# A change to a kernel

A Trainium2 kernel in raw Bass. Each change is traced through the code before it is run; then its result is given, and at the end why.

## The inputs

From the reference program:

~~~python
D_MODEL = 1024
BATCH = 1
SEQ = 512
DEPTH = 4
N_MIXERS = 3
EXPAND = 2
D_INNER = EXPAND * D_MODEL
POOL_WINDOWS = (2, 4, 8, 16)
N_POOL_GROUPS = len(POOL_WINDOWS)
POOL_GROUP = D_INNER // N_POOL_GROUPS
CONV_WIDTH = 3
N_HEADS = 16
QK_NOPE_DIM = 128
QK_ROPE_DIM = 64
V_HEAD_DIM = D_INNER // N_HEADS
Q_LORA_RANK = 384
KV_LORA_RANK = 256
MLA_IN_DIM = Q_LORA_RANK + KV_LORA_RANK + QK_ROPE_DIM + D_INNER
ATTN_SCALE = (QK_NOPE_DIM + QK_ROPE_DIM) ** -0.5
ROPE_BASE = 10000.0
Q_BLOCK = 128
NORM_EPS = 1e-6
MAX_POS_OFFSET = 1024
N_POOL = (DEPTH + 2) // 3
N_CONV = (DEPTH + 1) // 3
N_MLA = DEPTH // 3
DEPTH_2 = 1
HEAD_DIM = 64
SWA_HEADS = 4
SWA_KV_HEADS = 2
SWA_WINDOW = 128
SWA_BLOCK = 128
MOBA_HEADS = 4
MOBA_BLOCK = 256
MOBA_TOPK = 3
MOBA_QCHUNK = 64
DN_HEADS = 4
DN_HEAD_DIM = 128
DN_CONV = 4
DN_CHUNK = 64
D_FF = 2816
FFN_CONV = 3
NEG_INF = -1e30
SWA_Q = SWA_HEADS * HEAD_DIM
SWA_KV = SWA_KV_HEADS * HEAD_DIM
MOBA_W = MOBA_HEADS * HEAD_DIM
def setup_inputs(seed=0):
    out = dict(first_inputs(seed))
    for name, value in second_inputs(seed + 1).items():
        if name != "x":
            out[name + "_2"] = value
    return out
def setup_inputs(seed=0):
    import zlib
    import numpy as np
    out = dict(_drawn_inputs(seed))
    spreads = {}
    factors = {'mla_norm': 8.0,
     'mla_q_norm': 8.0,
     'mla_kv_norm': 8.0,
     'swa_sinks_2': 64.0,
     'ffn_conv_b_2': 3.436}
    for name, (base, spread) in spreads.items():
        noise = np.random.default_rng([zlib.crc32(name.encode()), seed]).standard_normal(out[name].shape)
        drawn = base * np.exp(spread * noise) if base else spread * noise
        out[name] = __import__('jax').numpy.asarray(drawn.astype(out[name].dtype))
    for name, factor in factors.items():
        out[name] = (out[name] * factor).astype(out[name].dtype)
    return out
~~~

## The kernel

This version passes the check below. Parts that the changes do not touch are left out, as marked.

~~~python
import concourse.bass as bass
import concourse.mybir as mybir
from contextlib import ExitStack
F32 = mybir.dt.float32
F32R = mybir.dt.float32r
I32 = mybir.dt.int32
ALU = mybir.AluOpType
ACT = mybir.ActivationFunctionType
AX = mybir.AxisListType
P = 128
S = 512
D = 1024
# ... lines 13 to 24 left out
LEVELS = 6
CHUNK = 64
SLOPES = [2.0 ** -(i + 1) for i in range(8)]
SLOPES_SWA, SLOPES_MOBA = SLOPES[0::2], SLOPES[1::2]
# ... lines 29 to 32 left out
PARAMS = {}
# ... lines 34 to 55 left out
class Count:
# ... lines 57 to 64 left out
        self.i, self.per, self.first = i, per, self.n
    def leave(self, times):
        assert self.n == self.first + self.per, (self.n, self.first, self.per)
        self.n, self.i = self.first + self.per * times, None
# ... lines 69 to 72 left out
        self.made = 0
    def next(self, name):
        assert self.names[self.made] == name, (self.names[self.made], name)
        self.made += 1
        return self.made
    def __getitem__(self, name):
        return self.value[name]
def mixer_order():
    order = [("dve", "ydt"), ("act", "tanh"), ("pe", "colsum"), ("act", "e1"), ("act", "ln"), ("act", "nega"),
             ("act", "sqrt"), ("dve", "beta"), ("dve", "g"), ("dve", "rc"), ("pe", "rnt"), ("dve", "rn"),
# ... lines 83 to 97 stand in the diff
    slot = 0
    for c in range(8):
        order += [("pe", ("nv", c)), ("act", ("vn", c)), ("pe", ("o", c)), ("act", ("oc", c))]
        if c < 7:
            order += [("pe", ("su", c)), ("dve", ("st", c))]
        for _ in range(4 if c < 7 else 4 + 3):
            if slot < n_blocks:
                order += [("pe", ("s", slot)), ("dve", ("mx", slot)), ("act", ("ex", slot))]
            if 1 <= slot <= n_blocks:
                order += [("dve", ("nr", slot - 1))]
            if 2 <= slot <= n_blocks + 1:
                order += [("pe", ("t", slot - 2)), ("act", ("pc", slot - 2))]
            if slot >= 3:
                order += [("pe", ("pv", slot - 3))]
                if (slot - 3) % 8 == 7:
                    order += [("act", ("mc", (slot - 3) // 8))]
# ... lines 114 to 137 left out
    per["pool1"] = per["pool0"]
    return sum(per[p] for p in phases) + RING
def program(nc, x_in, stream, params_in, consts_in, consts2_in, pos_in, out, phases):
    ctx = ExitStack()
    with ctx:
        def sb(name, shape, dt=F32, on=ctx):
            return on.enter_context(nc.sbuf_tensor(name, shape, dt))
        def sem(name):
# ... lines 146 to 158 stand in the diff
        w_stage = sb("w_stage", [P, RING, S])
        w_hi = sb("w_hi", [P, RING, S], F32R)
        w_lo = sb("w_lo", [P, RING, S], F32R)
        params = sb("params_sb", [P, NPARAMS])
        consts = sb("consts_sb", [P, NCONSTS])
        ones = sb("ones", [P, P])
        rstd = sb("rstd", [P, S])
        std = sb("std", [P, S])
# ... lines 167 to 204 left out
        vt = sb("vt", [P, 2, S], F32, over)
# ... lines 206 to 218 left out
        kf = sb("kf", [P, 4, S], F32, over)
        qf = sb("qf", [P, 4, S], F32, over)
        vf = sb("vf", [P, 4, S], F32, over)
        zc = sb("zc", [P, 4, S], F32, over)
        cpad = sb("cpad", [P, 4 + S], F32, over)
        rows = sb("rows", [P, S], F32, over)
# ... lines 225 to 229 left out
        xt = sb("xt", [P, 4, 4, P], F32, over)
# ... lines 231 to 233 left out
        vbeta = sb("vbeta", [P, 4, 4, P], F32, over)
        kdec = sb("kdec", [P, 4, 4, P], F32, over)
# ... lines 236 to 239 left out
        cy = sb("cy", [P, 2, S], F32, over)
        cols = sb("cols", [P, 4, 68], F32, over)
        rc = sb("rc", [P, 32], F32, over)
        ceg = sb("ceg", [P, 4, 4], F32, over)
        cbe = sb("cbe", [P, 4, 4], F32, over)
        ckd = sb("ckd", [P, 4, 4], F32, over)
        absy, rn = cy[:, 0, :], cy[:, 1, :]
        egl = sb("egl", [P, 4, 8], F32, over)
# ... lines 248 to 254 stand in the diff
        aux = ctx.enter_context(nc.psum_tensor("aux", [P, 4, S], F32))
        loaded = [sem("loaded0"), sem("loaded1")]
        set_up = sem("set_up")
        x_loaded = [sem(f"x_loaded{h}") for h in range(4)]
        stored = sem("stored")
        stage_free = sem("stage_free")
        hi_done = sem("hi_done")
        slot_free = sem("slot_free")
# ... lines 263 to 298 left out
        mix_pe, mix_dve, mix_act = sem("mix_pe"), sem("mix_dve"), sem("mix_act")
        order = mixer_order()
        PE_STEP, DVE_STEP, ACT_STEP = (Steps([name for eng, name in order if eng == e]) for e in ("pe", "dve", "act"))
        def banks(i):
            return proj[:, i, :] if i < BANKS else aux[:, i - BANKS, :]
        def blocks_of(ap):
            return ap.rearrange("p (b k) -> p b k", k=P)
# ... lines 306 to 312 stand in the diff
            return tile, qb, half, first * P, (qb + 1 - first) * P
        block = ctx.enter_context(nc.Block())
        def par(name, f):
            at = f + PARAMS[name]
            return params[:, bass.ds(at, 1)]
        def con(name, n=1, at=0):
            return consts[:, CONSTS[name] + at:CONSTS[name] + at + n]
# ... lines 320 to 346 left out
        def _(pool):
            pool.memset(ones[:, :], 1.0).then_inc(stage_free, RING)
            def lo(i, s):
                pool.wait_ge(hi_done, i * RING + (s + 1))
                pool.tensor_tensor(w_lo[:, s, :], w_stage[:, s, :], w_hi[:, s, :].bitcast(F32),
                                   ALU.subtract).then_inc(stage_free, 1)
# ... lines 353 to 358 left out
        def _(pe):
# ... lines 360 to 362 left out
            def products(bank, blocks, rhs, first_wait=None, hold=False):
# ... lines 364 to 368 left out
                for b in range(blocks):
# ... lines 370 to 374 left out
                    cols = slice(b % 4 * P, b % 4 * P + P)
# ... lines 376 to 378 left out
                    mm = pe.matmul(o, w_lo[:, slot, cols], hi, start=False, stop=(b == blocks - 1))
                    if (b % 4 == 3 or b == blocks - 1) and not hold:
                        mm.then_inc(slot_free, 1)
# ... lines 382 to 406 left out
            def latent_attention():
# ... lines 408 to 421 left out
                pe.matmul(aux[:, 2, :], con("fold", P), tk[:, :], start=True, stop=True).then_inc(extra_done, 1)
                pe.wait_ge(lat_done, 5)
                of_lat = lambda first: (lambda k: (lat_h[:, first + k, :], lat_l[:, first + k, :]))
                def kv_tokens():
                    pe.wait_ge(taken, tile.now(1))
                    bank, slot = tile.n % BANKS, unit.n % RING
                    for blk in range(4):
                        toks = slice(blk * P, blk * P + P)
                        o = proj[:, bank, toks]
                        for k in range(2):
                            cols = slice((2 + k) * P, (3 + k) * P)
                            pe.matmul(o, lat_h[:, 3 + k, toks], w_hi[:, slot, cols], start=(k == 0), stop=False)
                            pe.matmul(o, lat_l[:, 3 + k, toks], w_hi[:, slot, cols], start=False, stop=False)
                            mm = pe.matmul(o, lat_h[:, 3 + k, toks], w_lo[:, slot, cols], start=False, stop=(k == 1))
                    mm.then_inc(slot_free, 1)
# ... lines 437 to 449 left out
                def turn(qb):
# ... lines 451 to 453 left out
                    at = qb * (qb + 1) // 2
                    for kb in range(qb + 1):
                        mm = pe.transpose(aux[:, 3, kb * P:kb * P + P], pr[:, at + kb, :], con("ident", P))
                    mm.then_inc(turned, 1)
                def head(b, nxt, z):
# ... lines 459 to 470 left out
                    if z:
                        pe.wait_ge(og_done, heads.now())
# ... lines 473 to 480 left out
                    for qb in range(4):
                        for kb in range(qb + 1):
                            mm = pe.matmul(aux[:, 0, qb * P:qb * P + P], vt[:, b, kb * P:kb * P + P],
                                           pt[:, qb * (qb + 1) // 2 + kb, :], start=(kb == 0), stop=(kb == qb))
                    mm.then_inc(heads_done, 1)
                    heads.up()
                def first_scores(b):
                    pe.wait_ge(taken, tile.now() + BANKS)
                    scores(b, 0)
                    scores(b, 1)
                ex, tr, z_tiles, heads = Count(), Count(), Count(), Count()
                q_up(); q_up(); k_up(); kv_tokens()
                first_scores(0)
                with Rolled(pe, 7, {unit: 8, tile: 8, ex: 8, tr: 8, z_tiles: 1, heads: 2}):
                    head(0, True, False)
# ... lines 496 to 502 stand in the diff
                def spread_row(h, b, rows_of, n, row):
                    return pe.matmul(head_bank(h, b), consts[0:n, CONSTS["ident"] + row:CONSTS["ident"] + row + 1]
                                     .broadcast_to([n, P]), rows_of[0:n, :], start=True, stop=True)
                def per_block(h, b, stationary, moving, turn=False):
                    for blk in range(4):
                        o = blocks_of(head_bank(h, b))[:, blk, :]
                        if turn:
                            mm = pe.transpose(o, moving(blk), con("ident", P))
# ... lines 511 to 555 stand in the diff
            def small_columns():
                pe.wait_ge(heads_in, 24)
                pe.wait_ge(taken, tile.now() + BANKS)
                for blk in range(4):
                    for i in range(8):
                        c = blk * 8 + i
                        mm = pe.matmul(banks(0)[:, c:c + 1], squares8[:, i, blk * P:blk * P + P], ones[:, 0:1],
                                       start=True, stop=True)
                mm.then_inc(mix_pe, 1)
                PE_STEP.next("colsum")
                pe.wait_ge(mix_dve, DVE_STEP["rc"])
                for blk in range(4):
                    mm = pe.transpose(banks(1)[0:8, blk * P:blk * P + P], rc[:, blk * 8:blk * 8 + 8], con("ident", P))
                mm.then_inc(mix_pe, 1)
                PE_STEP.next("rnt")
                for blk in range(4):
                    mm = pe.transpose(banks(2)[:, blk * 68:blk * 68 + 68], rows[0:68, blk * P:blk * P + P],
                                      consts[0:68, CONSTS["ident"]:CONSTS["ident"] + 68])
                mm.then_inc(mix_pe, 1)
                PE_STEP.next("rowt")
                pe.wait_ge(mix_dve, DVE_STEP["cd"])
            def chunk(c):
                blk, r = c // 2, CHUNK * (c % 2)
                toks = slice(c * CHUNK, c * CHUNK + CHUNK)
                if c == 0:
                    pe.wait_ge(mix_act, ACT_STEP["avc", 3])
                else:
                    pe.wait_ge(mix_dve, DVE_STEP["st", c - 1])
                    pe.wait_ge(mix_act, ACT_STEP["oc", c - 1])
                for h in range(4):
                    o = banks(0)[r:r + CHUNK, h * P:h * P + P]
                    mm = pe.matmul(o, xt[:, h, blk, r:r + CHUNK], vbeta[:, h, blk, :], start=(h == 0), stop=(c == 0),
                                   skip_group_check=True)
                    if c:
                        mm = pe.matmul(o, vf[:, h, toks], state[:, h, :], start=False, stop=True,
                                       skip_group_check=True)
                mm.then_inc(mix_pe, 1)
# ... lines 593 to 597 left out
                pe.wait_ge(mix_act, ACT_STEP["vn", c])
                for h in range(4):
                    mm = pe.matmul(banks(2)[:, h * CHUNK:h * CHUNK + CHUNK], vnew[r:r + CHUNK, h * P:h * P + P],
                                   blocks_of(kf[:, h, :])[r:r + CHUNK, blk, r:r + CHUNK],
                                   start=(c == 0 and h == 0), stop=True, skip_group_check=True)
                mm.then_inc(mix_pe, 1)
                PE_STEP.next(("o", c))
                if c < 7:
                    for h in range(4):
                        mm = pe.matmul(banks(1)[:, h * P:h * P + P], kdec[r:r + CHUNK, h, blk, :],
                                       vnew[r:r + CHUNK, h * P:h * P + P], start=(h == 0), stop=True,
                                       skip_group_check=True)
                    mm.then_inc(mix_pe, 1)
                    PE_STEP.next(("su", c))
            def attend(slot):
                n = slot
                if n < 32:
                    tl, qb, half, first, w = attention_block(n)
# ... lines 616 to 618 left out
                    if n >= 2:
                        pe.wait_ge(mix_dve, DVE_STEP["mx", n - 2])
                    pe.matmul(banks(3 + n % 2)[:, 0:w], q[:, qb * P:qb * P + P], k[:, first:first + w],
                              start=True, stop=True).then_inc(mix_pe, 1)
                    PE_STEP.next(("s", n))
                n = slot - 2
                if 0 <= n < 32:
                    w = attention_block(n)[4]
                    pe.wait_ge(mix_dve, DVE_STEP["nr", n])
                    if n:
                        pe.wait_ge(mix_act, ACT_STEP["pc", n - 1])
                    for kb in range(w // P):
                        mm = pe.transpose(banks(5)[:, kb * P:kb * P + P], score_bufs[n % 3][:, kb, :], con("ident", P))
                    mm.then_inc(mix_pe, 1)
                    PE_STEP.next(("t", n))
                n = slot - 3
                if 0 <= n < 32:
                    tl, qb, half, first, w = attention_block(n)
                    head = 2 * (tl % 2) + half
                    at = 64 * (head // 2) if tl < 2 else P + 64 * head
                    if n % 8 == 0 and tl >= 2:
                        pe.wait_ge(mix_act, ACT_STEP["mc", tl - 2])
# ... lines 641 to 655 stand in the diff
                        pe.wait_ge(mix_act, ACT_STEP["avc", blk - 2])
                    for i, v in enumerate((a_kv[:, 1, :], b_v[:, 0, :], b_v[:, 1, :])):
                        mm = pe.transpose(banks(4 * (blk % 2) + 1)[:, i * P:i * P + P], v[:, blk * P:blk * P + P], con("ident", P))
                    mm.then_inc(mix_pe, 1)
                    PE_STEP.next(("av", blk))
                slot = 0
                for c in range(8):
                    chunk(c)
# ... lines 664 to 666 left out
                pe.wait_ge(mix_act, ACT_STEP["osq", 3])
                for blk in range(4):
                    for h in range(4):
                        mm = pe.matmul(banks(0)[:, blk * 4 + h:blk * 4 + h + 1], osq[:, h, blk * P:blk * P + P], ones[:, 0:1],
                                       start=True, stop=True)
                mm.then_inc(mix_pe, 1)
                PE_STEP.next("osum")
                pe.wait_ge(mix_dve, DVE_STEP["orc"])
                for blk in range(4):
                    mm = pe.transpose(banks(1)[0:4, blk * P:blk * P + P], rc[:, blk * 4:blk * 4 + 4], con("ident", P))
                mm.then_inc(mix_pe, 1)
                PE_STEP.next("ornt")
                for h in range(4):
                    pe.wait_ge(mix_dve, DVE_STEP["orn"] if h < 2 else DVE_STEP["on", h - 2])
                    pe.matmul(banks(2 + h % 2), consts[0:4, CONSTS["ident"] + h:CONSTS["ident"] + h + 1]
                              .broadcast_to([4, P]), rn[0:4, :], start=True, stop=True).then_inc(mix_pe, 1)
# ... lines 683 to 720 left out
        def _(act):
            unit, tile = Count(), Count()
            sqs, hs, stds, als, prods, silus, gates, xs = (Count() for _ in range(8))
            def his(n):
                for _ in range(n):
# ... lines 726 to 732 left out
                    act.activation(w_hi[:, u % RING, :], w_stage[:, u % RING, :], ACT.Copy).then_inc(hi_done, 1)
# ... lines 734 to 739 left out
            def residual_tile(f, gain):
                square(x[:, f, :])
                if gain:
                    act.activation(xh[:, f, :], x[:, f, :], ACT.Identity, scale=par(gain, f)).then_inc(xh_done, 1)
                    hs.up()
            def deviation():
                stds.up()
                act.wait_ge(stat_done, stds.n)
                act.activation(std[:, :], aux[:, 0, :], ACT.Sqrt, bias=con("eps"), scale=1.0 / D).then_inc(std_done, 1)
# ... lines 749 to 763 left out
            def operand(slot, wait, value):
                act.wait_ge(wait, value)
                act.activation(act_h[:, slot, :], prod[:, :], ACT.Copy).then_inc(ah_done, 1)
            def latent_attention(gain):
# ... lines 768 to 778 left out
                for bank, n in ((0, 384), (1, 256)):
# ... lines 780 to 783 left out
                    act.activation(std[:, :], aux[:, bank, :], ACT.Sqrt, bias=con("eps"), scale=1.0 / n).then_inc(std_done, 1)
                for f in range(5):
# ... lines 786 to 789 left out
                    act.activation(lat_h[:, f, :], lat[:, f, :], ACT.Identity, scale=gain_f).then_inc(lath_done, 1)
# ... lines 791 to 799 left out
                def expo(qb):
                    at, n = qb * (qb + 1) // 2, qb + 1
# ... lines 802 to 831 left out
                for k in range(IT):
                    if k == 0:
                        act.wait_ge(og_done, IT)
                    act.activation(act_h[:, k, :], og[:, k, :], ACT.Copy).then_inc(ah_done, 1)
            def hybrid_mixer():
                act.dma_start(consts2[:, :], consts2_in).then_inc(consts2_loaded, 16)
                ins = Count()
                def conv_tile(n, to, square_to=None):
# ... lines 840 to 842 left out
                    if square_to is not None:
                        act.wait_ge(heads_in, ins.now())
# ... lines 845 to 862 left out
                def made(i, name):
                    i.then_inc(mix_act, 1)
                    act.wait_ge(mix_act, ACT_STEP.next(name))
                act.wait_ge(mix_dve, DVE_STEP["ydt"])
                made(act.activation(raw[0:4, :], raw[0:4, :], ACT.Tanh, scale=0.5), "tanh")
                made(act.activation(absy[32:36, :], absy[32:36, :], ACT.Exp, scale=-1.0), "e1")
                made(act.activation(absy[32:36, :], absy[32:36, :], ACT.Ln, bias=ones[32:36, 0:1]), "ln")
                made(act.activation(nega[32:36, :], params[32:36, PARAMS["a_log"]:PARAMS["a_log"] + 1], ACT.Exp), "nega")
                act.wait_ge(mix_pe, PE_STEP["colsum"])
                made(act.activation(rc[:, :], banks(0)[:, 0:32], ACT.Sqrt, bias=con("eps")), "sqrt")
                act.wait_ge(mix_dve, DVE_STEP["cols"])
# ... lines 874 to 900 stand in the diff
                        tl, qb, half, first, w = attention_block(n)
                        s = score_rows[n % 3][:, 0:w]
                        act.wait_ge(mix_dve, DVE_STEP["mx", n])
                        e = act.activation(s, s, ACT.Exp, bias=soft[:, n % 3, 0:1], accum_out=soft[:, n % 3, 1:2])
                        if tl < 2:
                            head = PARAMS["sinks"] + 2 * tl + half
                            e = act.activation(soft[:, n % 3, 2:3], params[:, head:head + 1], ACT.Exp, bias=soft[:, n % 3, 0:1])
                        made(e, ("ex", n))
                    n = slot - 2
                    if 0 <= n < 32:
                        w = attention_block(n)[4]
                        act.wait_ge(mix_pe, PE_STEP["t", n])
                        made(act.activation(e_mat[:, n % 2, 0:w // P, :], blocks_of(banks(5)[:, 0:w]), ACT.Copy), ("pc", n))
                    n = slot - 3
                    if 0 <= n < 32 and n % 8 == 7:
                        act.wait_ge(mix_pe, PE_STEP["pv", n])
                        made(act.activation(mixed[:, n // 8, :], banks(6 + n // 8 % 2), ACT.Copy), ("mc", n // 8))
                slot = 0
                for c in range(8):
                    r = CHUNK * (c % 2)
                    act.wait_ge(mix_pe, PE_STEP["nv", c])
                    made(act.activation(vnew[r:r + CHUNK, :], banks(0)[r:r + CHUNK, :], ACT.Copy), ("vn", c))
                    act.wait_ge(mix_pe, PE_STEP["o", c])
# ... lines 924 to 930 left out
                act.wait_ge(mix_pe, PE_STEP["osum"])
                made(act.activation(rc[:, 0:16], banks(0)[:, 0:16], ACT.Sqrt, bias=con("eps"), scale=1.0 / P), "osqrt")
                act.wait_ge(mix_dve, DVE_STEP["on", 3])
                for k in range(DT):
                    act.activation(act_h[:, k, :], mixed[:, k, :], ACT.Copy).then_inc(ah_done, 1)
# ... lines 936 to 995 left out
        def _(dve):
            unit, tile, step = Count(), Count(), Count()
            sqs, hs, stds, prods, als, silus, gates, xs = (Count() for _ in range(8))
            def link(ins):
                ins.then_inc(dve_step, 1)
                dve.wait_ge(dve_step, step.up())
# ... lines 1002 to 1005 left out
            def take(ins):
                ins.then_inc(taken, 1)
                dve.wait_ge(taken, tile.up() + BANKS)
            def add_square():
                dve.wait_ge(sq_done, sqs.up())
                dve.tensor_tensor(ssum[:, :], ssum[:, :], sq[:, (sqs.n - 1) % 2, :], ALU.add).then_inc(ssum_done, 1)
                dve.wait_ge(ssum_done, sqs.now())
            def residual_tile(f, gain):
                add_square()
                if gain:
                    dve.wait_ge(xh_done, hs.up())
                    dve.scalar_tensor_tensor(xl[:, f, :], x[:, f, :], par(gain, f), xh[:, f, :].bitcast(F32),
                                             ALU.mult, ALU.subtract).then_inc(xl_done, 1)
# ... lines 1019 to 1063 left out
            def latent_attention():
# ... lines 1065 to 1119 left out
                def normal(qb):
                    at, n = qb * (qb + 1) // 2, qb + 1
                    dve.wait_ge(exp_done, en.up() + 2)
                    link(dve.reciprocal(small[:, 12 + qb:13 + qb], small[:, 8 + qb:9 + qb]))
                    dve.tensor_scalar(pr[:, at:at + n, :], pr[:, at:at + n, :], small[:, 12 + qb:13 + qb], None, ALU.mult).then_inc(probs_done, 1)
                def copy_turned(qb):
                    at, n = qb * (qb + 1) // 2, qb + 1
                    dve.wait_ge(turned, tn.up())
                    dve.tensor_copy(pt[:, at:at + n, :], aux[:, 3, 0:n * P].rearrange("p (b k) -> p b k", k=P)).then_inc(pt_done, 1)
# ... lines 1129 to 1182 left out
                for k in range(IT):
                    als.up()
                    dve.wait_ge(ah_done, als.now())
                    dve.tensor_tensor(act_l[:, k, :], og[:, k, :], act_h[:, k, :].bitcast(F32),
                                      ALU.subtract).then_inc(al_done, 1)
            def hybrid_mixer():
# ... lines 1189 to 1192 left out
                def conv_tile(n, f):
# ... lines 1194 to 1198 left out
                    for k in (1, 2, 3):
                        ins = dve.scalar_tensor_tensor(y_, cpad[:, k:k + S], par("dn_conv", f + 12 * k), y_, ALU.mult, ALU.add)
                        if k < 3:
                            link(ins)
                    ins.then_inc(conv_done, 1)
# ... lines 1204 to 1215 left out
                def made(ins, name):
                    ins.then_inc(mix_dve, 1)
                    dve.wait_ge(mix_dve, DVE_STEP.next(name))
# ... lines 1219 to 1222 left out
                dve.wait_ge(mix_act, ACT_STEP["nega"])
                made(dve.tensor_scalar(rows[0:4, :], raw[0:4, :], 0.5, 0.5, ALU.mult, ALU.add), "beta")
                link(dve.scalar_tensor_tensor(raw[32:36, :], raw[32:36, :], 0.0, absy[32:36, :], ALU.max, ALU.add))
                link(dve.tensor_scalar(raw[32:36, :], raw[32:36, :], nega[32:36, :], -1.0, ALU.mult, ALU.mult))
                link(dve.tensor_tensor_scan(rows[32:36, :], reset[32:36, :], raw[32:36, :], 0.0, ALU.mult, ALU.add))
                made(dve.tensor_copy(rows[64:68, :].rearrange("p (c k) -> p c k", k=CHUNK),
                                     rows[32:36, CHUNK - 1::CHUNK].unsqueeze(2).broadcast_to([4, 8, CHUNK])), "g")
                dve.wait_ge(mix_act, ACT_STEP["sqrt"])
                made(dve.reciprocal(rc[:, :], rc[:, :]), "rc")
                dve.wait_ge(mix_pe, PE_STEP["rnt"])
                made(dve.tensor_copy(rn[0:8, :], banks(1)[0:8, :]), "rn")
                dve.wait_ge(mix_pe, PE_STEP["rowt"])
                made(dve.tensor_copy(cols[:, :, :], banks(2)[:, 0:4 * 68].rearrange("p (b k) -> p b k", k=68)), "cols")
                dve.wait_ge(mix_act, ACT_STEP["cexp"])
                link(dve.tensor_tensor(cbe[:, :, :], cols[:, :, 0:4], ceg[:, :, :], ALU.mult))
# ... lines 1238 to 1306 stand in the diff
                        tl, qb, half, first, w = attention_block(n)
                        s = score_rows[n % 3][:, 0:w]
                        if tl < 2:
                            at, slope = CONSTS2["dist_swa"] + 2 * P - w, SLOPES_SWA[2 * tl + half]
                        else:
                            at, slope = CONSTS2["dist"] + 4 * P - w, SLOPES_MOBA[2 * (tl - 2) + half]
                        dve.wait_ge(mix_pe, PE_STEP["s", n])
                        link(dve.scalar_tensor_tensor(s, consts2[:, at:at + w], -slope, banks(3 + n % 2)[:, 0:w],
                                                      ALU.mult, ALU.add))
# ... lines 1316 to 1323 left out
                    if 0 <= n < 32:
                        tl, qb, half, first, w = attention_block(n)
                        s, k = score_rows[n % 3][:, 0:w], n % 3
                        dve.wait_ge(mix_act, ACT_STEP["ex", n])
# ... lines 1328 to 1332 left out
                for c in range(8):
                    if c < 7:
                        dve.wait_ge(mix_pe, PE_STEP["su", c])
                        for h in range(4):
                            if c:
                                ins = dve.scalar_tensor_tensor(state[:, h, :], state[:, h, :], egl[:, h, c:c + 1],
                                                               banks(1)[:, h * P:h * P + P], ALU.mult, ALU.add)
                            else:
                                ins = dve.tensor_copy(state[:, h, :], banks(1)[:, h * P:h * P + P])
# ... lines 1342 to 1345 left out
                dve.wait_ge(mix_act, ACT_STEP["osqrt"])
                made(dve.reciprocal(rc[:, 0:16], rc[:, 0:16]), "orc")
                dve.wait_ge(mix_pe, PE_STEP["ornt"])
                made(dve.tensor_copy(rn[0:4, :], banks(1)[0:4, :]), "orn")
                for h in range(4):
                    dve.wait_ge(mix_pe, PE_STEP["ob", h])
# ... lines 1352 to 1354 left out
                for k in range(DT):
                    als.up()
                    dve.wait_ge(ah_done, als.now())
                    dve.tensor_tensor(act_l[:, k, :], mixed[:, k, :], act_h[:, k, :].bitcast(F32),
                                      ALU.subtract).then_inc(al_done, 1)
# ... lines 1360 to 1368 left out
            for n, ph in enumerate(phases):
                nxt = NORM_OF[phases[n + 1]] if split_after(n) else None
                if ph.startswith("pool"):
                    link(dve.memset(upad[:, :, 0:PAD], 0.0))
                    for g, w in enumerate(WINDOWS):
                        for t in range(4):
# ... lines 1375 to 1380 left out
                            dve.scalar_tensor_tensor(prod[:, :], wsum[:, :], 1.0 / w, u[:, PAD:PAD + S],
                                                     ALU.mult, ALU.subtract).then_inc(prod_done, 1)
# ... lines 1383 to 1457 left out
    def tile(w, cols, pad=None):
# ... lines 1459 to 1546 left out
    def put(name, v, at=0):
# ... lines 1548 to 1602 left out
~~~

## The check

Each version is built for the chip and then run in the instruction-level simulator with its race detector on. The run must end, and the outputs must be finite and agree with the reference within bounds. A version can fail by a data race, a semaphore race, a deadlock, NaN or inf, wrong values, a read of memory that it has not written, or a refusal by the build. The simulator fills memory that was never written with NaN and refuses most reads of bytes that still belong to an earlier tile.

## Change 1, to the kernel above

~~~diff
--- before.py
+++ after.py
@@ -83,15 +83,16 @@
              ("pe", "rowt"), ("dve", "cols"), ("act", "cexp"), ("dve", "cd"), ("act", "ckd")]
     per_head = [("pe", "bk"), ("dve", "kf"), ("pe", "bq"), ("dve", "qf"), ("pe", "bb"), ("dve", "kb"), ("pe", "bg"),
                 ("dve", "dt"), ("act", "eg"), ("act", "egl"), ("act", "edt"), ("pe", "kt"), ("pe", "vt"),
-                ("dve", "vb"), ("dve", "kbe"), ("dve", "kd"), ("pe", "g1"), ("dve", "lt"), ("pe", "g2"),
-                ("dve", "at"), ("dve", "qd"), ("dve", "xt0"), ("pe", "x1"), ("act", "xc")]
+                ("act", "vb"), ("dve", "kbe kd"), ("pe", "g1"), ("dve", "lt xt0 e1"), ("pe", "g2"), ("dve", "at qd"),
+                ("pe", "x1"), ("act", "xc")]
     for l in range(1, LEVELS):
-        per_head += [("dve", f"e{l}"), ("pe", f"y{l}"), ("act", f"yc{l}"), ("pe", f"p{l}"), ("dve", f"xt{l}")]
+        per_head += [("pe", f"y{l}"), ("act", f"yc{l}")]
         if l < LEVELS - 1:
-            per_head += [("dve", f"x{l}")]
+            per_head += [("dve", f"e{l + 1}")]
+        per_head += [("pe", f"p{l}"), ("dve", f"xt{l}")]
     per_head += [("pe", "wt"), ("act", "nw")]
-    for pair in ((0, 1), (2, 3)):
-        order += [(e, (st, h)) for e, st in per_head for h in pair]
+    for e, steps in per_head:
+        order += [(e, (st, h)) for h in range(4) for st in steps.split()]
     for blk in range(4):
         order += [("pe", ("av", blk)), ("act", ("avc", blk))]
     n_blocks = 32
@@ -146,13 +147,13 @@
             return ctx.enter_context(nc.semaphore(name))
         x = sb("x_res", [P, DT, S])
         late = ExitStack()
-        x_mat = sb("x_mat", [P, 2, 4, P], F32, late)
-        y_mat = sb("y_mat", [P, 2, 4, P], F32, late)
-        l_mat = sb("l_mat", [P, 2, 4, P], F32, late)
-        e_mat = sb("e_mat", [P, 2, 4, P], F32, late)
-        d_mat = sb("d_mat", [P, 2, 4, P], F32, late)
-        eg = sb("eg", [P, 2, S], F32, late)
-        v_tok = sb("v_tok", [P, 4, 3 * P], F32, late)
+        x_mat = sb("x_mat", [P, 4, 4, P], F32, late)
+        y_mat = sb("y_mat", [P, 4, 4, P], F32, late)
+        l_mat = sb("l_mat", [P, 4, 4, P], F32, late)
+        e_mat = sb("e_mat", [P, 4, 4, P], F32, late)
+        d_mat = x_mat
+        eg = y_mat
+        v_tok = y_mat
         late.close()
         xh = sb("xh", [P, DT, S], F32R)
         xl = sb("xl", [P, DT, S], F32R)
@@ -248,7 +249,7 @@
         soft = sb("soft", [P, 3, 4], F32, over)
         nega = sb("nega", [P, 1], F32, over)
         over.close()
-        score_bufs = [x_mat[:, 0, :, :], x_mat[:, 1, :, :], y_mat[:, 0, :, :]]
+        score_bufs = [x_mat[:, i, :, :] for i in range(3)]
         score_rows = [b.rearrange("p b k -> p (b k)") for b in score_bufs]
         osq = squares8
         proj = ctx.enter_context(nc.psum_tensor("proj", [P, BANKS, S], F32))
@@ -306,7 +307,7 @@
         def level(l):
             return consts2[:, l * P:l * P + P].unsqueeze(1).broadcast_to([P, 4, P])
         def head_bank(h, i):
-            return banks(4 * (h % 2) + i)
+            return banks(2 * h + i)
         def attention_block(n):
             tile, qb, half = n // 8, n % 8 // 2, n % 2
             first = max(qb - 1, 0) if tile < 2 else 0
@@ -496,7 +497,7 @@
                     head(1, True, True)
                 head(0, True, False)
                 head(1, False, True)
-            def delta_heads(pair):
+            def delta_heads():
                 def made(ins, name):
                     ins.then_inc(mix_pe, 1)
                     PE_STEP.next(name)
@@ -511,45 +512,50 @@
                         else:
                             mm = pe.matmul(o, stationary(blk), moving(blk), start=True, stop=True)
                     return mm
-                for h in pair:
-                    pe.wait_ge(mix_act, ACT_STEP["nw", h - 2] if h >= 2 else ACT_STEP["ckd"])
+                heads = range(4)
+                pe.wait_ge(mix_act, ACT_STEP["ckd"])
+                for h in heads:
                     made(spread_row(h, 0, rn, 8, h), ("bk", h))
-                for h in pair:
+                for h in heads:
                     made(spread_row(h, 1, rn, 8, 4 + h), ("bq", h))
-                for h in pair:
-                    made(spread_row(h, 2, rows, 64, h), ("bb", h))
-                for h in pair:
-                    made(spread_row(h, 3, rows, 64, 32 + h), ("bg", h))
-                for h in pair:
+                for h in heads:
                     pe.wait_ge(mix_dve, DVE_STEP["kf", h])
+                    made(spread_row(h, 0, rows, 64, h), ("bb", h))
+                for h in heads:
+                    pe.wait_ge(mix_dve, DVE_STEP["qf", h])
+                    made(spread_row(h, 1, rows, 64, 32 + h), ("bg", h))
+                for h in heads:
+                    pe.wait_ge(mix_dve, DVE_STEP["kb", h])
                     made(per_block(h, 0, None, lambda blk: kf[:, h, blk * P:blk * P + P], turn=True), ("kt", h))
-                for h in pair:
-                    pe.wait_ge(mix_dve, DVE_STEP["qf", h])
+                for h in heads:
+                    pe.wait_ge(mix_act, ACT_STEP["egl", h])
                     made(per_block(h, 1, None, lambda blk: vf[:, h, blk * P:blk * P + P], turn=True), ("vt", h))
-                for h in pair:
-                    pe.wait_ge(mix_dve, DVE_STEP["kb", h])
-                    made(per_block(h, 2, lambda blk: kf[:, h, blk * P:blk * P + P],
-                                   lambda blk: e_mat[:, h % 2, blk, :]), ("g1", h))
-                for h in pair:
-                    pe.wait_ge(mix_act, ACT_STEP["egl", h])
-                    made(per_block(h, 3, lambda blk: kf[:, h, blk * P:blk * P + P],
+                for h in heads:
+                    pe.wait_ge(mix_dve, DVE_STEP["kd", h])
+                    made(per_block(h, 0, lambda blk: kf[:, h, blk * P:blk * P + P],
+                                   lambda blk: e_mat[:, h, blk, :]), ("g1", h))
+                for h in heads:
+                    pe.wait_ge(mix_act, ACT_STEP["vb", h])
+                    made(per_block(h, 1, lambda blk: kf[:, h, blk * P:blk * P + P],
                                    lambda blk: qf[:, h, blk * P:blk * P + P]), ("g2", h))
-                for h in pair:
+                for h in heads:
                     pe.wait_ge(mix_dve, DVE_STEP["xt0", h])
                     made(per_block(h, 0, None, lambda blk: xt[:, h, blk, :], turn=True), ("x1", h))
                 for l in range(1, LEVELS):
-                    for h in pair:
-                        pe.wait_ge(mix_dve, DVE_STEP[f"e{l}", h])
-                        pe.wait_ge(mix_act, ACT_STEP["xc" if l == 1 else f"yc{l - 1}", h])
-                        made(per_block(h, 1, lambda blk: e_mat[:, h % 2, blk, :],
-                                       lambda blk: x_mat[:, h % 2, blk, :]), (f"y{l}", h))
-                    for h in pair:
+                    for h in heads:
+                        if l == 1:
+                            pe.wait_ge(mix_dve, DVE_STEP["e1", h])
+                            pe.wait_ge(mix_act, ACT_STEP["xc", h])
+                        else:
+                            pe.wait_ge(mix_dve, DVE_STEP[f"xt{l - 1}", h])
+                        made(per_block(h, 1, lambda blk: e_mat[:, h, blk, :], lambda blk: x_mat[:, h, blk, :]), (f"y{l}", h))
+                    for h in heads:
                         pe.wait_ge(mix_act, ACT_STEP[f"yc{l}", h])
-                        mm = per_block(h, 2, lambda blk: y_mat[:, h % 2, blk, :], lambda blk: xt[:, h, blk, :])
+                        mm = per_block(h, 0, lambda blk: y_mat[:, h, blk, :], lambda blk: xt[:, h, blk, :])
                         if l < LEVELS - 1:
-                            mm = per_block(h, 3, lambda blk: xt[:, h, blk, :], lambda blk: y_mat[:, h % 2, blk, :])
+                            mm = per_block(h, 1, lambda blk: xt[:, h, blk, :], lambda blk: y_mat[:, h, blk, :])
                         made(mm, (f"p{l}", h))
-                for h in pair:
+                for h in heads:
                     pe.wait_ge(mix_dve, DVE_STEP[f"xt{LEVELS - 1}", h])
                     made(per_block(h, 0, lambda blk: blocks_of(vf[:, h, :])[:, blk, :],
                                    lambda blk: xt[:, h, blk, :]), ("wt", h))
@@ -641,15 +647,14 @@
                     pe.wait_ge(mix_act, ACT_STEP["pc", n])
                     for kb in range(w // P):
                         mm = pe.matmul(banks(6 + tl % 2)[64 * half:64 * half + 64, qb * P:qb * P + P],
-                                       v_tok[:, first // P + kb, at:at + 64], e_mat[:, n % 2, kb, :],
+                                       v_tok[:, first // P + kb, at // P, at % P:at % P + 64], e_mat[:, n % 2, kb, :],
                                        start=(kb == 0), stop=(kb == w // P - 1), skip_group_check=True)
                     mm.then_inc(mix_pe, 1)
                     PE_STEP.next(("pv", n))
             def hybrid_mixer():
                 project_in(27)
                 small_columns()
-                delta_heads((0, 1))
-                delta_heads((2, 3))
+                delta_heads()
                 pe.wait_ge(mix_act, ACT_STEP["nw", 3])
                 for blk in range(4):
                     if blk >= 2:
@@ -874,27 +879,34 @@
                 made(act.activation(ceg[:, :, :], cols[:, :, 32:36], ACT.Exp), "cexp")
                 act.wait_ge(mix_dve, DVE_STEP["cd"])
                 made(act.activation(ckd[:, :, :], ckd[:, :, :], ACT.Exp), "ckd")
-                for pair in ((0, 1), (2, 3)):
-                    for h in pair:
-                        act.wait_ge(mix_dve, DVE_STEP["dt", h])
-                        made(act.activation(eg[:, h % 2, :], head_bank(h, 3), ACT.Exp), ("eg", h))
-                    for h in pair:
-                        made(act.activation(egl[:, h, :], head_bank(h, 3)[:, CHUNK - 1::CHUNK], ACT.Exp), ("egl", h))
-                    for h in pair:
-                        made(act.activation(d_mat[:, h % 2, :, :], d_mat[:, h % 2, :, :], ACT.Exp), ("edt", h))
-                    for h in pair:
-                        act.wait_ge(mix_pe, PE_STEP["x1", h])
-                        made(act.activation(x_mat[:, h % 2, :, :], blocks_of(head_bank(h, 0)), ACT.Copy), ("xc", h))
-                    for l in range(1, LEVELS):
-                        for h in pair:
-                            act.wait_ge(mix_pe, PE_STEP[f"y{l}", h])
-                            made(act.activation(y_mat[:, h % 2, :, :], blocks_of(head_bank(h, 1)), ACT.Copy), (f"yc{l}", h))
-                    for h in pair:
-                        act.wait_ge(mix_pe, PE_STEP["wt", h])
-                        made(act.activation(vf[:, h, :], head_bank(h, 0), ACT.Copy, scale=-1.0), ("nw", h))
+                heads = range(4)
+                for h in heads:
+                    act.wait_ge(mix_dve, DVE_STEP["dt", h])
+                    made(act.activation(eg[:, h, :, :], blocks_of(head_bank(h, 1)), ACT.Exp), ("eg", h))
+                for h in heads:
+                    made(act.activation(egl[:, h, :], head_bank(h, 1)[:, CHUNK - 1::CHUNK], ACT.Exp), ("egl", h))
+                for h in heads:
+                    made(act.activation(d_mat[:, h, :, :], d_mat[:, h, :, :], ACT.Exp), ("edt", h))
+                for h in heads:
+                    act.wait_ge(mix_pe, PE_STEP["vt", h])
+                    for blk in range(4):
+                        ins = act.activation(vbeta[:, h, blk, :], head_bank(h, 1)[:, blk * P:blk * P + P], ACT.Copy,
+                                             scale=cols[:, blk, h:h + 1])
+                    made(ins, ("vb", h))
+                for h in heads:
+                    act.wait_ge(mix_pe, PE_STEP["x1", h])
+                    made(act.activation(x_mat[:, h, :, :], blocks_of(head_bank(h, 0)), ACT.Copy), ("xc", h))
+                for l in range(1, LEVELS):
+                    for h in heads:
+                        act.wait_ge(mix_pe, PE_STEP[f"y{l}", h])
+                        made(act.activation(y_mat[:, h, :, :], blocks_of(head_bank(h, 1)), ACT.Copy), (f"yc{l}", h))
+                for h in heads:
+                    act.wait_ge(mix_pe, PE_STEP["wt", h])
+                    made(act.activation(vf[:, h, :], head_bank(h, 0), ACT.Copy, scale=-1.0), ("nw", h))
                 for blk in range(4):
                     act.wait_ge(mix_pe, PE_STEP["av", blk])
-                    made(act.activation(v_tok[:, blk, :], banks(4 * (blk % 2) + 1)[:, 0:3 * P], ACT.Copy), ("avc", blk))
+                    made(act.activation(v_tok[:, blk, 0:3, :], banks(4 * (blk % 2) + 1)[:, 0:3 * P].rearrange("p (b k) -> p b k", k=P),
+                                        ACT.Copy), ("avc", blk))
                 def attend(slot):
                     n = slot
                     if n < 32:
@@ -1238,69 +1250,65 @@
                 made(dve.tensor_tensor(ckd[:, :, :], cols[:, :, 64:68], cols[:, :, 32:36], ALU.subtract), "cd")
                 dve.wait_ge(consts2_loaded, 16)
                 mask_t = consts2[:, CONSTS2["mask_t"]:CONSTS2["mask_t"] + P]
-                for pair in ((0, 1), (2, 3)):
-                    for h in pair:
-                        dve.wait_ge(mix_pe, PE_STEP["bk", h])
-                        made(dve.tensor_tensor(kf[:, h, :], kf[:, h, :], head_bank(h, 0), ALU.mult), ("kf", h))
-                    for h in pair:
-                        dve.wait_ge(mix_pe, PE_STEP["bq", h])
-                        made(dve.scalar_tensor_tensor(qf[:, h, :], head_bank(h, 1), P ** -0.5, qf[:, h, :],
-                                                      ALU.mult, ALU.mult), ("qf", h))
-                    for h in pair:
-                        dve.wait_ge(mix_pe, PE_STEP["bb", h])
-                        made(dve.tensor_tensor(e_mat[:, h % 2, :, :], blocks_of(kf[:, h, :]), blocks_of(head_bank(h, 2)),
-                                               ALU.mult), ("kb", h))
-                    for h in pair:
-                        dve.wait_ge(mix_pe, PE_STEP["bg", h])
-                        for blk in range(4):
-                            ins = dve.scalar_tensor_tensor(d_mat[:, h % 2, blk, :], head_bank(h, 3)[:, blk * P:blk * P + P],
-                                                           cols[:, blk, 32 + h:33 + h], mask_t, ALU.subtract, ALU.add)
-                        made(ins, ("dt", h))
-                    for h in pair:
-                        dve.wait_ge(mix_pe, PE_STEP["vt", h])
-                        for blk in range(4):
-                            ins = dve.tensor_scalar(vbeta[:, h, blk, :], head_bank(h, 1)[:, blk * P:blk * P + P],
-                                                    cols[:, blk, h:h + 1], None, ALU.mult)
-                        made(ins, ("vb", h))
-                    for h in pair:
-                        dve.wait_ge(mix_act, ACT_STEP["ckd"])
-                        for blk in range(4):
-                            ins = dve.tensor_scalar(vf[:, h, blk * P:blk * P + P], head_bank(h, 0)[:, blk * P:blk * P + P],
-                                                    cbe[:, blk, h:h + 1], None, ALU.mult)
-                        made(ins, ("kbe", h))
-                    for h in pair:
-                        for blk in range(4):
-                            ins = dve.tensor_scalar(kdec[:, h, blk, :], head_bank(h, 0)[:, blk * P:blk * P + P],
-                                                    ckd[:, blk, h:h + 1], None, ALU.mult)
-                        made(ins, ("kd", h))
-                    for h in pair:
-                        dve.wait_ge(mix_pe, PE_STEP["g1", h])
-                        dve.wait_ge(mix_act, ACT_STEP["edt", h])
-                        made(dve.tensor_tensor(l_mat[:, h % 2, :, :], blocks_of(head_bank(h, 2)), d_mat[:, h % 2, :, :],
-                                               ALU.mult), ("lt", h))
-                    for h in pair:
-                        dve.wait_ge(mix_pe, PE_STEP["g2", h])
-                        made(dve.tensor_tensor(blocks_of(kf[:, h, :]), blocks_of(head_bank(h, 3)), d_mat[:, h % 2, :, :],
-                                               ALU.mult), ("at", h))
-                    for h in pair:
-                        made(dve.tensor_tensor(qf[:, h, :], qf[:, h, :], eg[:, h % 2, :], ALU.mult), ("qd", h))
-                    for h in pair:
-                        link(dve.tensor_tensor(xt[:, h, :, :], l_mat[:, h % 2, :, :], level(0), ALU.mult))
-                        made(dve.scalar_tensor_tensor(xt[:, h, :, :], xt[:, h, :, :], -1.0,
-                                                      con("ident", P).unsqueeze(1).broadcast_to([P, 4, P]),
-                                                      ALU.mult, ALU.add), ("xt0", h))
-                    for l in range(1, LEVELS):
-                        for h in pair:
-                            dve.wait_ge(mix_pe, PE_STEP["x1" if l == 1 else f"p{l - 1}", h])
-                            made(dve.tensor_tensor(e_mat[:, h % 2, :, :], l_mat[:, h % 2, :, :], level(l), ALU.mult), (f"e{l}", h))
-                        for h in pair:
-                            dve.wait_ge(mix_pe, PE_STEP[f"p{l}", h])
-                            made(dve.tensor_tensor(xt[:, h, :, :], xt[:, h, :, :], blocks_of(head_bank(h, 2)),
-                                                   ALU.subtract), (f"xt{l}", h))
+                heads = range(4)
+                for h in heads:
+                    dve.wait_ge(mix_pe, PE_STEP["bk", h])
+                    made(dve.tensor_tensor(kf[:, h, :], kf[:, h, :], head_bank(h, 0), ALU.mult), ("kf", h))
+                for h in heads:
+                    dve.wait_ge(mix_pe, PE_STEP["bq", h])
+                    made(dve.scalar_tensor_tensor(qf[:, h, :], head_bank(h, 1), P ** -0.5, qf[:, h, :],
+                                                  ALU.mult, ALU.mult), ("qf", h))
+                for h in heads:
+                    dve.wait_ge(mix_pe, PE_STEP["bb", h])
+                    made(dve.tensor_tensor(e_mat[:, h, :, :], blocks_of(kf[:, h, :]), blocks_of(head_bank(h, 0)),
+                                           ALU.mult), ("kb", h))
+                for h in heads:
+                    dve.wait_ge(mix_pe, PE_STEP["bg", h])
+                    for blk in range(4):
+                        ins = dve.scalar_tensor_tensor(d_mat[:, h, blk, :], head_bank(h, 1)[:, blk * P:blk * P + P],
+                                                       cols[:, blk, 32 + h:33 + h], mask_t, ALU.subtract, ALU.add)
+                    made(ins, ("dt", h))
+                for h in heads:
+                    dve.wait_ge(mix_pe, PE_STEP["kt", h])
+                    for blk in range(4):
+                        if h == 0 and blk == 0:
+                            dve.wait_ge(mix_pe, PE_STEP["vt", 3])
+                            dve.wait_ge(mix_act, ACT_STEP["ckd"])
+                        ins = dve.tensor_scalar(vf[:, h, blk * P:blk * P + P], head_bank(h, 0)[:, blk * P:blk * P + P],
+                                                cbe[:, blk, h:h + 1], None, ALU.mult)
+                    made(ins, ("kbe", h))
+                    for blk in range(4):
+                        ins = dve.tensor_scalar(kdec[:, h, blk, :], head_bank(h, 0)[:, blk * P:blk * P + P],
+                                                ckd[:, blk, h:h + 1], None, ALU.mult)
+                    made(ins, ("kd", h))
+                for h in heads:
+                    dve.wait_ge(mix_pe, PE_STEP["g1", h])
+                    dve.wait_ge(mix_act, ACT_STEP["edt", h])
+                    made(dve.tensor_tensor(l_mat[:, h, :, :], blocks_of(head_bank(h, 0)), d_mat[:, h, :, :],
+                                           ALU.mult), ("lt", h))
+                    link(dve.tensor_tensor(xt[:, h, :, :], l_mat[:, h, :, :], level(0), ALU.mult))
+                    made(dve.scalar_tensor_tensor(xt[:, h, :, :], xt[:, h, :, :], -1.0,
+                                                  con("ident", P).unsqueeze(1).broadcast_to([P, 4, P]),
+                                                  ALU.mult, ALU.add), ("xt0", h))
+                    made(dve.tensor_tensor(e_mat[:, h, :, :], l_mat[:, h, :, :], level(1), ALU.mult), ("e1", h))
+                for h in heads:
+                    dve.wait_ge(mix_pe, PE_STEP["g2", h])
+                    made(dve.tensor_tensor(blocks_of(kf[:, h, :]), blocks_of(head_bank(h, 1)), d_mat[:, h, :, :],
+                                           ALU.mult), ("at", h))
+                    made(dve.tensor_tensor(qf[:, h, :], qf[:, h, :], eg[:, h, :, :].rearrange("p b k -> p (b k)"),
+                                           ALU.mult), ("qd", h))
+                for l in range(1, LEVELS):
+                    if l < LEVELS - 1:
+                        for h in heads:
+                            dve.wait_ge(mix_pe, PE_STEP[f"y{l}", h])
+                            made(dve.tensor_tensor(e_mat[:, h, :, :], l_mat[:, h, :, :], level(l + 1), ALU.mult), (f"e{l + 1}", h))
+                    for h in heads:
+                        dve.wait_ge(mix_pe, PE_STEP[f"p{l}", h])
                         if l < LEVELS - 1:
-                            for h in pair:
-                                made(dve.tensor_tensor(x_mat[:, h % 2, :, :], x_mat[:, h % 2, :, :],
-                                                       blocks_of(head_bank(h, 3)), ALU.subtract), (f"x{l}", h))
+                            link(dve.tensor_tensor(x_mat[:, h, :, :], x_mat[:, h, :, :], blocks_of(head_bank(h, 1)),
+                                                   ALU.subtract))
+                        made(dve.tensor_tensor(xt[:, h, :, :], xt[:, h, :, :], blocks_of(head_bank(h, 0)),
+                                               ALU.subtract), (f"xt{l}", h))
                 def attend(slot):
                     n = slot
                     if n < 32:
~~~

### Trace

1. The diff, in order.
 - `mixer_order`: `vb` moves to act. `kbe kd`, `lt xt0 e1` and `at qd` become per-head groups on dve. `xt0` and `e1` now precede `at` and `qd`, `x{l}` is dropped, and four heads replace pairs.
 - Buffers: `x_mat`, `y_mat`, `l_mat`, `e_mat` grow to [P,4,4,P]; `d_mat = x_mat`, `eg = y_mat`, `v_tok = y_mat`.
 - `score_bufs` becomes `x_mat` slots 0 to 2.
 - `head_bank(h, i)` becomes `banks(2 * h + i)`.
 - PE `delta_heads` covers four heads on two banks each, with new waits.
 - `pv` indexes the 4-D `v_tok`; `delta_heads()` is called once.
 - ACT takes over `vb`, and `eg` and `avc` get new shapes.
 - DVE is reordered to match, and the x update is linked before `xt{l}`.

2. Space. Before: five matrices of 4096 B, `eg` 4096 B and `v_tok` 6144 B, which is 30720 B. After: 4 × 8192 = 32768 B. `late` closes before `xh` and `xl` are made. With `range(8)` chunks in `act_h` style and D=1024 giving DT=8, each is 8·512·4 = 16384 B, together 32768 B. The overlay ends exactly where `xl` ends.

3. Step names. For dve the order list gives kf, qf, kb, dt (four heads each), then kbe0 kd0 kbe1 kd1 and so on, then lt0 xt0_0 e1_0 up to head 3, then at0 qd0 to head 3, then e2 ×4, xt1 ×4. The DVE code calls `made` in that same sequence, and `link` does not touch `mix_dve`. ACT: eg, egl, edt, vb, xc, yc1, ..., nw; the code matches. PE: bk, bq, bb, bg, kt, vt, g1, g2, x1, y1, p1, ...; this matches too. Relative to `kd` of head 3 = K, the values are lt0 = K+1, xt0_0 = K+2, e1_0 = K+3, e1_3 = K+12, at0 = K+13, qd0 = K+14, at3 = K+19.

4. Early bank reuse. Head 0 has banks 0 and 1, head 3 has 6 and 7. `bk` waits `ckd`, after `rn` and `cols` were copied out of banks 1 and 2. `bb` overwrites bank 2h after `kf` h; `bg` overwrites 2h+1 after `qf` h. `kt` waits `kb` h. `vt` waits `egl` h, which follows `dt` h and `eg` h, the other readers of that bank. `g1` waits `kd` h, after both reads of bank 2h; `g2` waits `vb` h. All ordered.

5. Does `kbe` overwrite `vf` before `vt` reads it? At h=0, blk=0 the DVE waits `PE_STEP["vt", 3]`, so all four transposes are complete. `e1` overwrites `e_mat` h after the same loop trip waited `g1` h, the reader. `qd` overwrites `qf` h after `g2` h. These hold. ACT `vb` reads PSUM and writes fp32 SBUF with a [P,1] scale, a form the Trainium skill's ScalarE page allows.

6. Does the alias `d_mat = x_mat` keep D alive until its last reader? Writers: `dt`, then ACT `edt`. Readers: `lt` h and `at` h, the latter `dve.tensor_tensor(blocks_of(kf[:, h, :]), blocks_of(head_bank(h, 1)), d_mat[:, h, :, :], ...)`. The next writer of the same bytes is ACT `act.activation(x_mat[:, h, :, :], blocks_of(head_bank(h, 0)), ACT.Copy)`, named `xc`.
 Its only new wait is `PE_STEP["x1", h]`. PE `x1` waits `DVE_STEP["xt0", h]`. For head 0 that value is K+2, while `at` 0 is K+13. Earlier PE waits before `x1` are `kd` on dve and `vb` on act, all lower. Earlier ACT waits on dve end at `dt`.
 So no chain leads from `at` 0 to `xc` 0. In the old order `xt0` came after `at` and `qd`, and `d_mat` was a separate buffer, so the same wait carried more.

7. Head 0 in time: DVE completes xt0_0 at K+2 and still has e1_0 and three heads of four operations each before `at` 0. PE, with `g1` and `g2` issued, needs only K+2 to transpose `xt` 0, and ACT then copies into `x_mat` 0. The overwrite can readily land before the `at` 0 read. For head 3, `xt0` is K+11 and `at` 3 is K+19, again unordered. `lt` h itself precedes `xt0` h, so that reader is covered.

8. Bank 2h+1: `g2` h writes it and `at` h reads it. The next writer is `y1` h, which waits `DVE_STEP["e1", h]` and `ACT_STEP["xc", h]`. For head 0 that is K+3, again below K+13. PE may write bank 1 while or before DVE reads the `g2` product. The Trainium skill's PSUM page requires guarding by bank and quadrant between two engines; no semaphore does here.

9. The alias `eg = y_mat`: `qd` h reads it at K+14 for head 0, while ACT `yc1` 0 writes `y_mat` 0 after `PE_STEP["y1", 0]`, whose dve wait was K+3. This pair also lacks an order.

10. Later levels. `e{l+1}` waits `y{l}` h, the last PE reader of `e_mat`. `p{l}` waits `yc{l}` h before writing bank 2h+1. `y{l}` waits `xt{l-1}` h, which follows the linked x update, so both reads of the banks and the `x_mat` write are covered. For l=2 the wait `xt1` lies after every `at` and `qd`, so the hole exists only at level 1.

11. Attention. `avc` writes `y_mat` as `v_tok` after `av`, which follows `nw` 3 and hence all `p5` reads. For head 3, `at` = 128 + 192 = 320 gives block 2, columns 64 to 127, inside the copied `0:3`. `score_bufs` in `x_mat` does not meet `v_tok`.

12. Weighing. The counts agree and every wait is reachable, so no deadlock is seen. At least three pairs are unordered on every schedule: `at` against `xc` on `x_mat`, `at` against `y1` in PSUM, `qd` against `yc1` on `y_mat`. Wrong values would follow too, but the race detector should meet the unordered access first. The forecast is a data race, first at `xc` 0 with `at` 0.

Verdict before the run: it fails with a data race (chance of passing: 3 in 100).

### Result

The version failed with a data race.

~~~text
PsumBankConflict: PSUM bank conflict (core 0): DVE READ(proj) and the earlier PE WRITE(proj) both use PSUM bank 1, partitions 0-31, and nothing orders them: the earlier instruction is PE instruction #7533 and engine DVE is only synchronized with PE instructions through #7501.
Prior Instruction I-3905 :  PE Matmult out=[dt.float32@proj_set+896:[[2048, 128], [1, 128]]] in=[dt.float32@x_mat_set+384:[[2048, 128], [1, 128]], dt.float32@e_mat_set+384:[[2048, 128], [1, 128]]] start_tensor_calc=True stop_tensor_calc=True tile_size=(128, 128) tile_position=(0, 0)  update:S[mix_pe]++1
Current Instruction I-10959 : DVE TensorTensor wait:S[mix_pe]>=32 out=[dt.float32@kf_set:[[2048, 128], [1, 512]]] in=[dt.float32@proj_set+512:[[2048, 128], [1, 512]], dt.float32@x_mat_set:[[2048, 128], [1, 512]]] op=AluOpType.mult  update:S[mix_dve]++1
~~~

## Trying a fix

Step 8 found it: PE #7533 ends `y1` of head 0 in bank 1, while DVE `at` 0 waits `mix_pe>=32` (`g2` 0, #7501). Steps 6 and 9 are the same missing order. Waiting for `qd` h before `x1` h orders all three; a wait at `y1` would leave `xc` uncovered.

~~~diff
--- before.py
+++ after.py
@@ -540,5 +540,5 @@
                                    lambda blk: qf[:, h, blk * P:blk * P + P]), ("g2", h))
                 for h in heads:
-                    pe.wait_ge(mix_dve, DVE_STEP["xt0", h])
+                    pe.wait_ge(mix_dve, DVE_STEP["qd", h])
                     made(per_block(h, 0, None, lambda blk: xt[:, h, blk, :], turn=True), ("x1", h))
                 for l in range(1, LEVELS):
~~~

`qd` h follows `xt0` h and `at` h on DVE, so the new wait still covers `xt` and also puts `x1`, then `xc`, `y1` and `yc1`, behind both readers. PE issues every `g2` before `x1`, so `at` never waits on something behind this wait and no cycle arises. No count or space changes. What remains is a hidden fault in the overlay or left-out lines; the later levels and attention read as ordered. Chance of passing: 88 in 100.

The patched version passed the check.

The pass bears out the missing order behind `x1`; the message names `at` 0 as the reader and `y1` 0 as the writer, no run tested the two SBUF pairs apart from that one, and the patched version was not run on a chip. The patch cures the fault and keeps the four-head layout and the aliases. It gives up letting `x1` h overlap `at` h and `qd` h. A `qd` wait on ACT before `xc` h would by the code cover the same pairs, but was not run.

## Why change 1 failed

Two engines must be ordered by PSUM bank and quadrant, a rule of the Trainium skill's PSUM page. On a chip, accesses that meet can give a collision error with wrong data, and swapped ones lose the `g2` product. Before the change, `xt0` followed `at` and `qd`, so the wait before `x1` implied both; `g2` and `y1` also used different banks, and `d_mat` and `eg` had buffers of their own.

The trace in hindsight. Step 8 decided it and names the reported pair. False: step 12, "first at `xc` 0 with `at` 0"; the message reports `y1` 0 against `at` 0 in PSUM. Step 10's "only at level 1" holds within the level loop; `xc`, which stands before the loop, is open too by step 6. Steps 8 and 9 give `y1` 0 its own wait, K+3, but leave out that PE had already waited for `xt0` 3, K+11; that is still below K+13, so the finding stands. The SBUF pairs `at` with `xc` and `qd` with `yc1` are not named by the message: likely real by the code, and ordered in the patched version by the `qd` wait. Its pass also agrees with the closures in steps 4, 5 and 11. That wrong values would follow was not shown by a run.

To carry over. When a change reorders steps on one engine and leaves another engine's wait on a named step, list which reads and writes that wait used to imply, and recheck each buffer and PSUM bank read or overwritten behind it, newly aliased buffers included.
